# A change to a kernel

A Trainium2 kernel in Tile. Each change is traced through the code before it is run; then its result is given, and at the end why.

## The inputs

From the reference program:

~~~python
D_MODEL = 1024
BATCH = 1
SEQ = 1024
DEPTH = 1
RWKV_HEADS = 8
RWKV_HEAD_DIM = 64
RWKV_WIDTH = RWKV_HEADS * RWKV_HEAD_DIM
DECAY_LORA = 64
AAA_LORA = 64
GATE_LORA = 160
RWKV_SIZES = (RWKV_WIDTH, RWKV_WIDTH, RWKV_WIDTH, DECAY_LORA, AAA_LORA, GATE_LORA)
RWKV_COLS = sum(RWKV_SIZES)
RWKV_GN_EPS = 64e-5
LRU_WIDTH = 512
LRU_BLOCKS = 8
LRU_BLOCK_DIM = LRU_WIDTH // LRU_BLOCKS
CONV_WIDTH = 4
LRU_C = 8.0
ATTN_HEAD_DIM = 64
DILATION_PAIRS = ((128, 1), (512, 4), (2048, 16))
N_GROUPS = len(DILATION_PAIRS)
HEADS_PER_GROUP = 4
ATTN_HEADS = N_GROUPS * HEADS_PER_GROUP
ATTN_WIDTH = ATTN_HEADS * ATTN_HEAD_DIM
ATTN_OUT_WIDTH = HEADS_PER_GROUP * ATTN_HEAD_DIM
BLK = 128
N_BUCKETS = 32
MAX_DISTANCE = 2048
NEG_INF = -1e30
N_BRANCHES = 3
D_FF = 4 * D_MODEL
RMS_EPS = 1e-6
IN_SIZES = (RWKV_COLS, LRU_WIDTH, LRU_WIDTH, ATTN_WIDTH, ATTN_WIDTH, ATTN_WIDTH, N_BRANCHES * D_MODEL)
D_IN = sum(IN_SIZES)
kernel_name = 'hybrid_rwkv7_rglru_dilated_attn_block'
~~~

The reference program's inputs, by name, type and shape:

~~~text
x: float32 [1, 1024, 1024]
rel_bias: float32 [32, 12]
norm_mix_g: float32 [1, 1024]
w_in: float32 [1, 1024, 8224]
rwkv_mu: float32 [1, 1824]
rwkv_w0: float32 [1, 512]
rwkv_w_up: float32 [1, 64, 512]
rwkv_a0: float32 [1, 512]
rwkv_a_up: float32 [1, 64, 512]
rwkv_g_up: float32 [1, 160, 512]
rwkv_k_k: float32 [1, 512]
rwkv_k_a: float32 [1, 512]
rwkv_r_k: float32 [1, 8, 64]
rwkv_ln_g: float32 [1, 512]
rwkv_ln_b: float32 [1, 512]
proj_a: float32 [1, 512, 1024]
conv_w: float32 [1, 4, 512]
conv_b: float32 [1, 512]
lru_wa: float32 [1, 8, 64, 64]
lru_ba: float32 [1, 512]
lru_wx: float32 [1, 8, 64, 64]
lru_bx: float32 [1, 512]
lru_lambda: float32 [1, 512]
proj_b: float32 [1, 512, 1024]
q_norm_g: float32 [1, 64]
k_norm_g: float32 [1, 64]
proj_c: float32 [1, 256, 1024]
w_out: float32 [1, 1024, 1024]
norm_mlp_g: float32 [1, 1024]
mlp_up: float32 [1, 1024, 4096]
mlp_down: float32 [1, 4096, 1024]
~~~

## The kernel

This version passes the check below. Parts that the changes do not touch are left out, as marked.

~~~python
import math
from contextlib import ExitStack, nullcontext
import numpy as np
import concourse.bass as bass
import concourse.tile as tile
from concourse import mybir
from concourse._compat import with_exitstack
F32 = mybir.dt.float32
F32R = mybir.dt.float32r
AF = mybir.ActivationFunctionType
ALU = mybir.AluOpType
AX = mybir.AxisListType
PSUM = bass.MemoryType.PSUM
DRAM = bass.MemoryType.DRAM
P = 128
T = 1024
D = 1024
KT = D // P
H = 512
DFF = 4096
RW = 512
LW = 512
KAPPA = math.exp(-0.5)
GN_EPS = 64e-5
RMS_EPS = 1e-6
NEG = -1e30
C_R, C_K, C_V, C_W, C_G = 0, 512, 1024, 1536, 1664
C_BX, C_BY, C_Q, C_KK, C_VV, C_Z = 1824, 2336, 2848, 3616, 4384, 5152
DILS = (1, 4, 8)
C_R_COLS = 320
N_BUCKETS = 32
MAX_DISTANCE = 2048
EW = 384
def _bucket(d):
    me = N_BUCKETS // 2
    d = np.maximum(d, 0)
    large = me + (
        np.log(np.maximum(d, 1).astype(np.float32) / np.float32(me))
        / np.float32(math.log(MAX_DISTANCE / me))
        * np.float32(N_BUCKETS - me)
    ).astype(np.int32)
    large = np.minimum(large, N_BUCKETS - 1)
    return np.where(d < me, d, large)
def shape_consts():
# ... lines 45 to 60 left out
    for gi, dil in enumerate(DILS):
        valid = (rel >= 0) & (rel <= 128) if gi < 2 else (rel >= 0) & (rel < 128) & (rel % 2 == 0)
        oh = np.zeros((33, EW), np.float32)
        bk = _bucket(np.maximum(rel, 0) * dil)
# ... lines 65 to 67 left out
    return g, r, a
PAR_ROWS = {}
def _par_layout():
    n = na = 0
    for name, cnt in (
        ("ng", 8), ("cw", 16), ("cb", 4), ("ba", 4), ("bx", 4), ("lam", 4), (None, 0),
        ("mur", 4), ("muk", 4), ("muv", 4), ("muw", 1), ("mug", 2), ("w0", 4), ("a0", 4), ("kk", 4), ("ka", 4),
        ("rk", 4), ("lng", 4), ("lnb", 4), ("qg", 1), ("kg", 1), ("mg", 8),
    ):
        if name is None:
            na = n
            continue
        PAR_ROWS[name] = n
        n += cnt
    return na, n
N_PAR_A, N_PAR = _par_layout()
def inv_sqrt(nc, dst, src, scale, eps, v, y, t):
    V = nc.vector
    V.tensor_scalar(v, src, scale, eps, ALU.mult, ALU.add)
    nc.scalar.activation(y, v, AF.Sqrt)
    V.reciprocal(y, y)
    V.tensor_tensor(t, y, y, ALU.mult)
    V.tensor_tensor(t, t, v, ALU.mult)
    V.tensor_scalar(t, t, -0.5, 1.5, ALU.mult, ALU.add)
    V.tensor_tensor(dst, y, t, ALU.mult)
def spread(S, dst, src):
    for h in range(2):
        s = src(h)
        n = dst.shape[1]
        S.dma_start(dst[64 * h : 64 * h + 64, :], bass.AP(tensor=s.tensor, offset=s.offset, ap=[[0, 64], [1, n]]))
@with_exitstack
def hybrid_block(ctx, tc, io, out, dbg=None):
    nc = tc.nc
    V, A, G, S, PE = nc.vector, nc.scalar, nc.gpsimd, nc.sync, nc.tensor
    dbg = dbg or {}
    cp = ctx.enter_context(tc.tile_pool(name="cp", bufs=1))
    wp = ctx.enter_context(tc.tile_pool(name="wp", bufs=1))
    dr = ctx.enter_context(tc.tile_pool(name="dr", bufs=1, space=DRAM))
    pg = ctx.enter_context(tc.tile_pool(name="pg", bufs=2, space=PSUM))
    pw = ctx.enter_context(tc.tile_pool(name="pw", bufs=1, space=PSUM))
    def psum(tag, bufs, name):
        return pw.tile([P, 512], F32, tag=tag, name=name, bufs=bufs)
    ya_d = dr.tile([RW, T], F32, name="ya_d")
    yb_d = dr.tile([LW, T], F32, name="yb_d")
    yc_d = dr.tile([P, T], F32, name="yc_d")
    eb_d = dr.tile([3, 12, EW], F32, name="eb_d")
    bias_d = dr.tile([3, 4, P, EW], F32, name="bias_d")
    ss_d = dr.tile([3, 8, T], F32, name="ss_d")
    rk_d = dr.tile([3, 64, P], F32, name="rk_d")
    cw_d = dr.tile([2, 3, 16, P], F32, name="cw_d")
    v_d = dr.tile([3, 8, P, 256], F32, name="v_d")
    qk_d = dr.tile([3, 2, 2, P, T], F32, name="qk_d")
    io = dict(io)
    io["st_d"] = dr.tile([3, 2, 32, P], F32, name="st_d")
    io["mg_d"] = [dr.tile([KT, P, T], F32, name=f"mg{b}_d") for b in range(2)]
    hpool = tc.tile_pool(name="hT", bufs=1)
    hp = hpool.__enter__()
    hh_t = hp.tile([P, KT, T], F32R, name="hh")
    hl_t = hp.tile([P, KT, T], F32R, name="hl")
    n1 = tc.tile_pool(name="n1", bufs=2)
    np1 = n1.__enter__()
    x2d = io["x"][0]
    xts = []
    def load_x(i):
        xts.append(np1.tile([P, D], F32, tag="xt", name=f"xt{i}", bufs=KT))
        S.dma_start(xts[i], x2d[i * P : (i + 1) * P, :])
    load_x(0)
    cg = cp.tile([P, 258], F32, name="cg")
    S.dma_start(cg, io["c_g"])
    for i in range(1, 4):
        load_x(i)
    ident, ones_blk, headsel = cg[:, 0:128], cg[:, 128:256], cg[:, 256:258]
    par = cp.tile([P, N_PAR], F32, name="par")
    der = cp.tile([P, 64], F32, name="der")
    sst = cp.tile([P, 3, 2, 2, 2, 8], F32, name="sst")
    V.memset(der[:, 63:64], 1.0)
    A.activation(der[:, 63:64], der[:, 63:64], AF.Sqrt)
    rows = lambda ap: ap.rearrange("o (r c) -> (o r) c", c=P)
    def load_pars(name, n0, n1, srcs, engine):
        stg = np1.tile([n1 - n0, P], F32, name=f"stg_{name}")
        V.memset(stg, 0.0)
        for key, off, ap in srcs:
            r0 = PAR_ROWS[key] - n0
            engine.dma_start(stg[r0 : r0 + ap.shape[0], off : off + ap.shape[1]], ap)
        def finish():
            pps = pg.tile([P, 512], F32, tag="g", name=f"pps_{name}")
            PE.transpose(pps[:, : n1 - n0], stg, ident[: n1 - n0, : n1 - n0])
            V.tensor_copy(par[:, n0:n1], pps[:, : n1 - n0])
        return finish
    mu = io["rwkv_mu"]
    load_pars("n", 0, 8, [("ng", 0, rows(io["norm_mix_g"]))], A)()
    lru_pars = load_pars("a", 8, N_PAR_A, [(k, 0, rows(io[n])) for k, n in (
        ("cb", "conv_b"), ("ba", "lru_ba"), ("bx", "lru_bx"), ("lam", "lru_lambda"))]
        + [("cw", 0, io["conv_w"].rearrange("o j (r c) -> (o j r) c", c=P))], G)
    def pc(key, i=0, n=P):
        return par[0:n, PAR_ROWS[key] + i : PAR_ROWS[key] + i + 1]
    def prange(key, n):
        return par[:, PAR_ROWS[key] : PAR_ROWS[key] + n]
    def omu(i, n=P):
        return der[0:n, i : i + 1]
    def tiny_rsqrt(pool, dst, src, scale, eps, shape, nm, bufs=2):
        tmp = [pool.tile(shape, F32, tag=f"rs_{t}", name=f"rs{t}_{nm}", bufs=bufs) for t in "vyt"]
        inv_sqrt(nc, dst, src, scale, eps, *tmp)
    def load_w(src, shape, nm):
        raw = wp.tile(shape, F32, tag="wraw", name=f"wr_{nm}", bufs=2)
        S.dma_start(raw, src)
        hi = wp.tile(shape, F32R, tag="whi", name=f"wh_{nm}", bufs=3)
        lo = wp.tile(shape, F32R, tag="wlo", name=f"wl_{nm}", bufs=3)
        A.copy(hi, raw)
        G.tensor_tensor(lo, raw, hi, ALU.subtract)
        return hi, lo
    def mm3(ps, pairs, first=True, last=True):
        n = len(pairs)
        for i, (lh, ll, rh, rl) in enumerate(pairs):
            PE.matmul(ps, lh, rh, start=first and i == 0, stop=False)
            PE.matmul(ps, lh, rl, start=False, stop=False)
            PE.matmul(ps, ll, rh, start=False, stop=last and i == n - 1)
    def load_cols(w2d, c0, n, nm):
        return load_w(w2d[:, c0 : c0 + n].rearrange("(k p) c -> p k c", p=P), [P, KT, n], nm)
    def gemm_pieces(w2d, c0, n, hh, hl, nm, evac, w=None):
        hi, lo = w or load_cols(w2d, c0, n, nm)
        for hf in range(2):
            ps = pg.tile([P, 512], F32, tag="g", name=f"g_{nm}_{hf}")
            mm3(ps[:n, :], [(hi[:, k, :], lo[:, k, :], hh[hf][:, k, :], hl[hf][:, k, :]) for k in range(KT)])
            evac(ps, hf)
            yield
    def norm_tile(pool, xt, nm, bufs=2):
        xn = pool.tile([P, D], F32, tag="nxn", name=f"xn_{nm}", bufs=bufs)
        ss = pool.tile([P, 1], F32, tag="nss", name=f"ss_{nm}", bufs=2)
        rs = pool.tile([P, 1], F32, tag="nrs", name=f"rs_{nm}", bufs=2)
        A.activation(xn, xt, AF.Square, accum_out=ss)
        tiny_rsqrt(pool, rs, ss, 1.0 / D, RMS_EPS, [P, 1], nm)
        V.tensor_scalar(xn, xt, rs, None, ALU.mult)
        return xn
    def norm_split(xns, gkey, hh, hl, ks, nm):
        for k in ks:
            ps = psum("w", 2, f"nt_{nm}{k}")
            for i in range(4):
                PE.transpose(ps[:, i * P : (i + 1) * P], xns[i][:, k * P : (k + 1) * P], ident)
            gcol = pc(gkey, k)
            last = A.activation(hh[:, k, :], ps, AF.Copy, scale=gcol)
            V.scalar_tensor_tensor(hl[:, k, :], ps, gcol, hh[:, k, :], ALU.mult, ALU.subtract)
        return last
    w_in = io["w_in"][0]
    hh, hl = ([t[:, :, hf * H : hf * H + H] for hf in range(2)] for t in (hh_t, hl_t))
    pieces = lambda c0, n, nm, evac, w=None: gemm_pieces(w_in, c0, n, hh, hl, nm, evac, w)
    gemm = lambda *args: [None for _ in pieces(*args)]
    def norm_half(hf):
        xns = [norm_tile(np1, xts[i], f"m{i}", 4) for i in range(4 * hf, 4 * hf + 4)]
        return norm_split(xns, "ng", hh[hf], hl[hf], range(KT), f"m{hf}")
    w0 = {(0, x): load_cols(w_in, c, P, f"w0{x}") for x, c in enumerate((C_BX, C_BY))}
    for i in range(4, KT):
        load_x(i)
    norm_half(0)
    def late_pars():
        load_pars("b", N_PAR_A, N_PAR, [("mur", 0, rows(mu[:, 0:1664])), ("mug", 0, mu[:, 1664:1824].rearrange("o (r c) -> (o r) c", c=80))]
            + [(k, 0, rows(io[n])) for k, n in (
                ("w0", "rwkv_w0"), ("a0", "rwkv_a0"), ("kk", "rwkv_k_k"), ("ka", "rwkv_k_a"), ("lng", "rwkv_ln_g"), ("lnb", "rwkv_ln_b"), ("mg", "norm_mlp_g"))]
            + [("rk", 0, io["rwkv_r_k"].rearrange("o (r h) c -> (o r) (h c)", h=2))]
            + [(k, o, io[n]) for k, n in (("qg", "q_norm_g"), ("kg", "k_norm_g")) for o in (0, 64)], S)()
        V.tensor_scalar(der[:, 0:15], prange("mur", 15), -1.0, 1.0, ALU.mult, ALU.add)
        V.tensor_scalar(der[:, 15:19], prange("kk", 4), -1.0, None, ALU.mult)
        V.tensor_scalar(der[:, 19:23], prange("ka", 4), -1.0, 1.0, ALU.mult, ALU.add)
        V.scalar_tensor_tensor(der[:, 23:24], pc("qg"), 0.125, pc("kg"), ALU.mult, ALU.mult)
        for j, key in enumerate(("w0", "a0", "ka", "kk")):
            V.tensor_scalar(der[:, 24 + 4 * j : 28 + 4 * j], prange(key, 4), 0.5, None, ALU.mult)
    if "no_lru" not in dbg:
        lru(tc, io, dbg, pieces, psum, pc, der, yb_d, lambda: norm_half(1), w0, lru_pars)
        bias_tiles(tc, io, psum, eb_d, bias_d)
    else:
        norm_half(1)
        lru_pars()
        bias_tiles(tc, io, psum, eb_d, bias_d)
    late_pars()
    if "hT" in dbg:
        S.dma_start(dbg["hT"][0], hh_t.bitcast(F32))
        S.dma_start(dbg["hT"][1], hl_t.bitcast(F32))
    n1.__exit__(None, None, None)
    with tc.tile_pool(name="vp", bufs=1) as vp:
        values = attn_values(tc, io, hh_t, hl_t, load_w, mm3, pg, vp, v_d)
        qks = attn_qk(tc, pieces, vp, pg, qk_d, cg, sst, ss_d, rk_d)
        if "no_rwkv" not in dbg:
            rwkv(tc, io, dbg, gemm, pieces, psum, pc, omu, der, cg, ya_d, tiny_rsqrt, values, qks)
        for f in (values, qks):
            for _ in f:
                pass
    ths, yc, pws = {}, [], []
    def load_pc(m):
        raw = wp.tile([P, 2, 256], F32, tag="wraw", name=f"p2r{m}", bufs=2)
        S.dma_start(raw, io["proj_c"][0][:, m * P : (m + 2) * P].rearrange("(k p) c -> p k c", p=P))
        wh = gt.tile([P, 2, 256], F32R, tag="pwh", name=f"p2h{m}", bufs=1)
        wl = gt.tile([P, 2, 256], F32R, tag="pwl", name=f"p2l{m}", bufs=1)
        A.copy(wh, raw)
        G.tensor_tensor(wl, raw, wh, ALU.subtract)
        return wh, wl
    gt_p = tc.tile_pool(name="gt", bufs=1)
    gt = gt_p.__enter__()
    gy = gt
    gy_p = tc.tile_pool(name="gy", bufs=1)
    gy2 = gy_p.__enter__()
    zs = gate_c_z(tc, pieces, gt, ths)
    def fills():
        yield from gate_ab(tc, io, pieces, pg, gt, gy2, wp, ya_d, yb_d, load_w, mm3)
        for cc in range(2):
            yc.append([gt.tile([P, T], F32R, tag=t, name=f"{t}2{cc}", bufs=2) for t in ("yh", "yl")])
        raw = wp.tile([P, T], F32, tag="wraw", name="yr2", bufs=2)
        S.dma_start(raw, yc_d)
        A.copy(yc[0][0], raw)
        V.tensor_tensor(yc[0][1], raw, yc[0][0], ALU.subtract)
        pws.append(load_pc(0))
        for _ in range(4):
            next(zs)
            yield
    fill = fills() if "mixers_only" not in dbg else iter(())
    if "no_attn" not in dbg:
        attention(tc, io, dbg, psum, der, cg, yc_d, yc, bias_d, sst, rk_d, cw_d, v_d, qk_d, fill)
    for _ in fill:
        pass
    gy_p.__exit__(None, None, None)
    if "mixers_only" in dbg:
        gt_p.__exit__(None, None, None)
        hpool.__exit__(None, None, None)
        return
    mp = tc.tile_pool(name="mh", bufs=1, side="right")
    mhp = mp.__enter__()
    mhi, mlo = ([[mhp.tile([P, H], F32R, name=f"{nm}{k}{hf}") for hf in range(2)] for k in range(KT)] for nm in ("mhi", "mlo"))
    last = gates_c(tc, io, psum, gt, zs, ths, mhi, mlo, yc, load_pc, pws[0], mm3)
    gt_p.__exit__(None, None, None)
    hpool.__exit__(None, None, None)
    tail(tc, io, last, dbg, psum, pg, mp, mhi, mlo, load_w, mm3, gemm_pieces, norm_tile, norm_split, out)
def attn_values(tc, io, hh, hl, load_w, mm3, pg, wp, v_d):
    nc = tc.nc
    A, S = nc.scalar, nc.sync
    w_in = io["w_in"][0]
    for g, dil in enumerate(DILS):
        wv = [load_w(w_in[512 * q : 512 * q + 512, C_VV + 256 * g : C_VV + 256 * g + 256].rearrange("(k p) c -> p k c", p=P),
                     [P, 4, 256], f"wv{g}{q}") for q in range(2)]
        sub = lambda t, k: t[:, k, :].rearrange("p (i r) -> p r i", r=dil)
        for s in range(8):
            if dil == 1:
                sel = lambda t, k: t[:, k, s * P : (s + 1) * P]
            elif dil == 4:
                sel = lambda t, k: sub(t, k)[:, s // 2, (s % 2) * P : (s % 2 + 1) * P]
            else:
                sel = lambda t, k: sub(t, k)[:, s, :]
            ps = pg.tile([P, 512], F32, tag="g", name=f"v{g}{s}")
            mm3(ps[:, 0:256], [(sel(hh, k), sel(hl, k), wv[k // 4][0][:, k % 4, :], wv[k // 4][1][:, k % 4, :]) for k in range(KT)])
            vo = wp.tile([P, H], F32, tag="vo", name=f"vo{g}{s}", bufs=4)
            A.copy(vo[:, 0:256], ps[:, 0:256])
            S.dma_start(v_d[g, s], vo[:, 0:256])
            yield
def attn_qk(tc, pieces, wp, pg, qk_d, cg, sst, ss_d, rk_d):
    nc = tc.nc
    V = nc.vector
    ident = cg[:, 0:128]
    hsel = wp.tile([P, 2], F32R, name="hsel")
    nc.gpsimd.tensor_copy(hsel, cg[:, 256:258])
    for g in range(3):
        for cc in range(2):
            for x, c0 in ((0, C_Q), (1, C_KK)):
                def ev(ps, hf, g=g, cc=cc, x=x):
                    dil = DILS[g]
                    n = H // dil
                    zo = wp.tile([P, dil, n], F32, tag="vo", name=f"zo{g}{cc}{x}{hf}", bufs=4)
                    nc.scalar.copy(zo.rearrange("p r i -> p i r"), ps.rearrange("p (i r) -> p i r", r=dil))
                    nc.sync.dma_start(qk_d[g, x, cc].rearrange("p (r i) -> p r i", r=dil)[:, :, hf * n : hf * n + n], zo)
                    sqh = wp.tile([P, H], F32R, tag="vo", name=f"zqh{g}{cc}{x}{hf}", bufs=4)
                    sql = wp.tile([P, H], F32R, tag="vo", name=f"zql{g}{cc}{x}{hf}", bufs=4)
                    sq = wp.tile([P, H], F32, tag="vo", name=f"zsq{g}{cc}{x}{hf}", bufs=4)
                    zf = zo.rearrange("p r i -> p (r i)")
                    nc.scalar.activation(sqh, zf, AF.Square)
                    nc.vector.tensor_tensor(sq, zf, zf, ALU.mult)
                    nc.gpsimd.tensor_tensor(sql, sq, sqh, ALU.subtract)
                    ps = pg.tile([P, 512], F32, tag="g", name=f"zss{g}{cc}{x}{hf}")
                    nc.tensor.matmul(ps[0:2, :], hsel, sqh, start=True, stop=False)
                    nc.tensor.matmul(ps[0:2, :], hsel, sql, start=False, stop=True)
                    nc.vector.tensor_copy(sq[0:2, :], ps[0:2, :])
                    o = ss_d[g, 4 * cc + 2 * x : 4 * cc + 2 * x + 2, :].rearrange("h (r i) -> h r i", r=dil)
                    nc.sync.dma_start(o[:, :, hf * n : hf * n + n], sq[0:2, :].rearrange("h (r i) -> h r i", r=dil))
                yield from pieces(c0 + 256 * g + P * cc, P, f"z{x}{g}{cc}", ev)
        tmp = wp.tile([64, 4, P], F32, tag="vo", name=f"rq{g}", bufs=4)
        r = tmp[:, 0, :]
        nc.sync.dma_start(r, ss_d[g].rearrange("c (s t) -> (c s) t", t=P))
        inv_sqrt(nc, r, r, 1.0 / 64, RMS_EPS, *(tmp[:, i, :] for i in range(1, 4)))
        nc.sync.dma_start(rk_d[g], r)
        ps = pg.tile([P, 512], F32, tag="g", name=f"rkt{g}")
        nc.tensor.transpose(ps[:, 0:64], r, ident[0:64, 0:64])
        V.tensor_copy(sst[:, g, :, :, :, :].rearrange("p c x h s -> p (c x h s)"), ps[:, 0:64])
def rwkv(tc, io, dbg, gemm, pieces, psum, pc, omu, der, cg, ya_d, tiny_rsqrt, values, qks):
    nc = tc.nc
    V, A, G, S, PE = nc.vector, nc.scalar, nc.gpsimd, nc.sync, nc.tensor
    ident, ones_blk, headsel = cg[:, 0:128], cg[:, 128:256], cg[:, 256:258]
    half = [slice(0, 64), slice(64, 128)]
    with tc.tile_pool(name="rc", bufs=1) as rc, tc.tile_pool(name="rf", bufs=2) as rf, tc.tile_pool(
        name="ru", bufs=2
    ) as ru, tc.tile_pool(name="rt", bufs=2) as rt, tc.tile_pool(name="rd", bufs=2, space=DRAM) as rd:
        cr = rc.tile([P, C_R_COLS], F32, name="cr")
# ... lines 365 to 370 left out
        rst = rc.tile([P, 256], F32, name="rst")
        V.memset(rst, 1.0)
        V.memset(rst[:, 0::64], 0.0)
        wau = rc.tile([P, RW], F32, name="wau")
        S.dma_start(wau[0:64, :], io["rwkv_w_up"][0])
        S.dma_start(wau[64:128, :], io["rwkv_a_up"][0])
        gu = rc.tile([80, 2, RW], F32, name="gu")
        S.dma_start(gu, io["rwkv_g_up"][0].rearrange("(j p) c -> p j c", p=80))
        uvts = [rc.tile([P, 2, 2, 2, 64], F32, name=f"uvt{b}") for b in range(2)]
        x32ts = [rc.tile([P, 2, P], F32, name=f"x32t{b}") for b in range(2)]
        ltos = [rc.tile([P, 2, P], F32, name=f"lto{b}") for b in range(2)]
        for t in (*uvts, *x32ts, *ltos):
            G.memset(t, 0.0)
        zl = rc.tile([P, 16], F32, name="zl")
        def shift_evac(dst, mui, mucol, n, zi):
            def ev(ps, hf):
                f = dst(hf)
                A.activation(f, ps[:n, :], AF.Copy, scale=omu(mui, n))
                V.scalar_tensor_tensor(f[:, 1:H], ps[:n, 0 : H - 1], mucol, f[:, 1:H], ALU.mult, ALU.add)
                if hf == 0:
                    V.tensor_copy(zl[:n, zi : zi + 1], ps[:n, H - 1 : H])
                else:
                    V.scalar_tensor_tensor(f[:, 0:1], zl[:n, zi : zi + 1], mucol, f[:, 0:1], ALU.mult, ALU.add)
            return ev
        wa = rc.tile([P, T], F32, name="wa")
        xg = rc.tile([80, 2, T], F32, name="xg")
        def lora():
            gemm(C_W, P, "xwa", shift_evac(lambda hf: wa[:, hf * H : hf * H + H], 12, pc("muw"), P, 12))
            for j in range(2):
                gemm(C_G + 80 * j, 80, f"xg{j}",
                     shift_evac(lambda hf, j=j: xg[:, j, hf * H : hf * H + H], 13 + j, pc("mug", j, 80), 80, 13 + j))
            for hf in range(2):
                sl = slice(hf * H, hf * H + H)
                A.activation(wa[0:64, sl], wa[0:64, sl], AF.Tanh)
                A.activation(xg[:, :, sl], xg[:, :, sl], AF.Sigmoid)
        fs, pins, dpins = {}, [], []
        def stream(nm, p):
            c0, mi = {"k": (C_K, 4), "r": (C_R, 0), "v": (C_V, 8)}[nm]
            def dst(hf):
                f = rf.tile([P, H], F32, tag=f"f{nm}", name=f"f{nm}{p}{hf}", bufs=4 if nm == "v" else 2)
                fs[(nm, p, hf)] = f
                return f
            return pieces(c0 + P * p, P, f"{nm}{p}", shift_evac(dst, mi + p, pc("mu" + nm, p), P, mi + p))
# ... lines 414 to 416 left out
        def phase_a(n):
# ... lines 418 to 422 left out
            t512 = lambda tag, bufs=1: ru.tile([P, H], F32, tag=tag, name=f"{tag}_{u}", bufs=bufs)
# ... lines 424 to 439 left out
            rn2 = ru.tile([P, 4, 2], F32, tag="rn2", name=f"rn2_{u}")
# ... lines 441 to 450 left out
            wc = ru.tile([P, 8], F32, tag="wc", name=f"wc_{u}")
            V.tensor_copy(wc, en.rearrange("p (c t) -> p c t", t=64)[:, :, 63])
            ar = ru.tile([P, 4, 4, 64], F32, tag="ar", name=f"ar_{u}")
            bk = ru.tile([P, 4, 4, 64], F32, tag="bk", name=f"bk_{u}")
# ... lines 455 to 458 left out
            lt = ru.tile([P, 2, 4, 64], F32, tag="lt", name=f"lt_{u}")
# ... lines 460 to 467 left out
            x16t = ru.tile([P, 8, 64], F32, tag="x16t", name=f"x16t_{u}")
            G.tensor_tensor(x16t, lt.rearrange("p h i t -> p (h i) t"), m_b.unsqueeze(1).to_broadcast([P, 8, 64]), ALU.mult)
            lc = ru.tile([P, 8, 16], F32, tag="lc", name=f"lc_{u}", bufs=1)
            V.tensor_reduce(lc, x16t.rearrange("p m (b t) -> p m t b", t=16), AX.X, ALU.add)
            ltd = rd.tile([8, 8, 16, 16], F32, tag="ltd", name=f"ltd_{u}")
            S.dma_start(ltd.rearrange("m b s t -> (b s) m t"), lc)
            gs = ru.tile([64, 16, 16], F32, tag="gs", name=f"gs_{u}", bufs=1)
            S.dma_start(gs.rearrange("p s t -> p (s t)"), ltd.rearrange("m b s t -> (m b) (s t)"))
            gx = ru.tile([64, 16, 16], F32, tag="gx", name=f"gx_{u}", bufs=1)
            gt = ru.tile([64, 64], F32, tag="gt", name=f"gt_{u}", bufs=1)
# ... lines 478 to 485 left out
            gxd = rd.tile([8, 8, 16, 16], F32, tag="gxd", name=f"gxd_{u}")
            S.dma_start(gxd.rearrange("m b s t -> (m b) (s t)"), gx.rearrange("p s t -> p (s t)"))
            xc = ru.tile([P, 8, 16], F32, tag="lc", name=f"xc_{u}", bufs=1)
# ... lines 489 to 492 left out
            units[n] = dict(rn2=rn2, wc=wc, ar=ar, bk=bk, lt=lt, x16t=x16t, xc=xc, x16=ru.tile([P, 8, 64], F32, tag="x16", name=f"x16_{u}"), fv=fv,
                            ysb=ru.tile([P, 4, 2, 64], F32, tag="ysb", name=f"ysb_{u}"),
                            st=ru.tile([P, 4, 2, 6], F32, tag="st", name=f"st_{u}", bufs=1),
                            mv=ru.tile([P, 4, 2, 2], F32, tag="mv", name=f"mv_{u}", bufs=1))
        def phase_a2(n):
            d = units[n]
            x16t, xc, x16 = d["x16t"], d["xc"], d["x16"]
            with tc.issue_after(dpins[-1].ins) if dpins else nullcontext():
                V.tensor_tensor(x16t.rearrange("p m (b t) -> p m b t", t=16), xc.unsqueeze(2).to_broadcast([P, 8, 4, 16]),
                                m_b.rearrange("p (b t) -> p b t", t=16).unsqueeze(1).to_broadcast([P, 8, 4, 16]), ALU.mult)
                V.transpose(x16.rearrange("p m t -> p (m t)"), x16t.rearrange("p m t -> p (m t)"))
        def phase_b(n, i, state):
# ... lines 505 to 512 left out
            PE.transpose(pt[:, 384:512], d["fv"][:, ti], ident)
            pins.append(mm)
            rz = rt.tile([P, 2, 2, 64], F32, tag="rz", name=f"rz_{w}")
            A.copy(rz[:, :, 1, :], v2(pt[:, 0:128]))
            bkt = rt.tile([P, 2, P], F32, tag="bkt", name=f"bkt_{w}")
# ... lines 518 to 521 left out
            ws = rt.tile([P, 2, 2, P], F32, tag="ws", name=f"ws_{w}")
            for h in range(2):
                hs = half[h]
                pw_ = psum("w", 2, f"wm_{w}{h}")
                for c in range(2):
                    PE.matmul(pw_[:, c * P : (c + 1) * P], bk[hs, i, 2 * c : 2 * c + 2, :].rearrange("p x t -> p (x t)"),
                              ar[hs, i, 1:3, :] if c == 0 else ar[hs, i, 0::3, :], start=True, stop=True)
                V.tensor_tensor(ws[:, h, :, :], v2(pw_[:, 0:256]), m_w.unsqueeze(1).to_broadcast([P, 2, P]), ALU.mult)
            lto = ltos[(4 * n + i) % 2]
# ... lines 531 to 537 left out
            qq = rt.tile([P, 2, 64], F32, tag="qq", name=f"qq_{w}", bufs=1)
# ... lines 539 to 555 left out
            z1 = rt.tile([P, 2, 2, 64], F32, tag="z1", name=f"z1_{w}", bufs=1)
# ... lines 557 to 564 left out
            for h in range(2):
                for c in range(2):
                    r = half[1 - c]
                    o = uvt[r, h, c, :, :].rearrange("p x d -> p (x d)")
                    if c == 0:
                        A.activation(o, pz[r, P * h : P * h + P], AF.Copy, scale=rn2[r, i, h : h + 1])
                    else:
                        V.tensor_scalar(o, pz[r, P * h : P * h + P], rn2[r, i, h : h + 1], None, ALU.mult)
            pb = [psum(f"ac{h}", 1, f"ac_{w}{h}") for h in range(2)]
# ... lines 574 to 578 left out
            rs = rt.tile([P, 2, P], F32, tag="rs", name=f"rs_{w}", bufs=1)
            dpins.append(V.tensor_tensor(v2(rs[:, 1, :]), v2(pb[1][:, 256:384]), i64.unsqueeze(1).to_broadcast([P, 2, 64]), ALU.add))
            V.tensor_tensor(rs[:, 0, :], pb[0][:, 256:384], ar[:, i, 2:4, :].rearrange("p c t -> p (c t)"), ALU.add)
            for c in range(2):
# ... lines 583 to 588 left out
                ns = rt.tile([P, 64], F32, tag="state", name=f"s_{w}{c}", bufs=3)
# ... lines 590 to 602 left out
        def phase_c(n):
            d = units.pop(n)
            p, hf = n // 2, n % 2
            u = f"{p}{hf}"
            sl = slice(hf * H, hf * H + H)
            cs = slice(p * P, (p + 1) * P)
            ysb, mv = d["ysb"], d["mv"]
            rk = ru.tile([P, H], F32, tag="sq", name=f"rk_{u}", bufs=1)
            for c in range(2):
                V.scalar_tensor_tensor(v44(rk)[:, :, c, :], d["ar"][:, :, 2 + c, :], pc("rk", p), d["bk"][:, :, 3 * c, :], ALU.mult, ALU.mult)
            ps = psum("w", 2, f"bo_{u}")
            PE.matmul(ps, ones_blk, rk, start=True, stop=True)
            ya = ru.tile([P, H], F32, tag="ec", name=f"ya_{u}", bufs=1)
            V.tensor_tensor(ya, ps, d["fv"], ALU.mult)
            rstd = ru.tile([P, 8], F32, tag="rstd", name=f"rstd_{u}", bufs=1)
            tiny_rsqrt(ru, rstd, mv.rearrange("p i h s -> p (i h) s")[:, :, 1], 1.0, GN_EPS, [P, 8], f"gn{u}")
            pt = psum("w", 2, f"yt_{u}")
            for i in range(4):
                for h in range(2):
                    V.tensor_scalar(ysb[:, i, h, :], ysb[:, i, h, :], mv[:, i, h, 0:1], rstd[:, 2 * i + h : 2 * i + h + 1],
                                    ALU.subtract, ALU.mult)
                PE.transpose(pt[:, i * P : (i + 1) * P], ysb[:, i, :, :].rearrange("p h d -> p (h d)"), ident)
            V.scalar_tensor_tensor(ya, pt, pc("lng", p), ya, ALU.mult, ALU.add)
            ps = psum("w", 2, f"g_{u}")
            for j in range(2):
                PE.matmul(ps, gu[:, j, cs], xg[:, j, sl], start=j == 0, stop=j == 1)
            V.scalar_tensor_tensor(ya, ya, pc("lnb", p), ps, ALU.add, ALU.mult)
            S.dma_start(ya_d[cs, sl], ya)
        def streams(p):
            for nm in "krv":
                yield from stream(nm, p)
        def take(it, n):
            for _ in range(n):
                next(it, None)
        lora()
        take(streams(0), 7)
        phase_a(0)
        phase_a2(0)
        st = None
        for n in range(8):
            p = n // 2
            if n % 2 == 0:
                st = None
                nxt = streams(p + 1) if p < 3 else iter(())
            for i in range(4):
                st = phase_b(n, i, st)
                if i == 0 and n < 7:
                    phase_a(n + 1)
                if i == 1 and n > 0:
                    phase_c(n - 1)
                if i == 1 and n < 7:
                    phase_a2(n + 1)
                if n % 2 == 0 and p < 3:
                    take(nxt, (2, 1, 2, 2)[i])
                else:
                    if n < 6:
                        take(values, 2)
                    take(qks, 1 if n < 6 or i % 2 == n % 2 else 2)
        phase_c(7)
        with tc.issue_after(pins[-1].ins):
            take(qks, 2)
        if "ya" in dbg:
            for p in range(4):
                S.dma_start(dbg["ya"][p * P : (p + 1) * P, :], ya_d[p * P : (p + 1) * P, :])
def lru(tc, io, dbg, pieces, psum, pc, der, yb_d, second_half, w0, lru_pars):
    nc = tc.nc
    V, A, G, S, PE = nc.vector, nc.scalar, nc.gpsimd, nc.sync, nc.tensor
    with tc.tile_pool(name="lc", bufs=1) as lc, tc.tile_pool(name="lu", bufs=2) as lu:
        zxs, gels, its = {}, {}, {}
        def start(c, x):
            if x == 0:
                zx = zxs[c] = lu.tile([P, T + 3], F32, tag="zx", name=f"zx{c}", bufs=2)
                V.memset(zx[:, 0:3], 0.0)
                its[(c, 0)] = pieces(C_BX + P * c, P, f"bx{c}", lambda ps, hf: A.copy(zx[:, 3 + hf * H : 3 + hf * H + H], ps), w0.get((c, 0)))
            else:
                gel = gels[c] = lu.tile([P, T], F32, tag="gel", name=f"gel{c}", bufs=2)
                its[(c, 1)] = pieces(C_BY + P * c, P, f"by{c}",
                                     lambda ps, hf: A.activation(gel[:, hf * H : hf * H + H], ps, AF.Gelu_apprx_tanh), w0.get((c, 1)))
        for key in ((0, 0), (0, 1), (1, 0)):
            start(*key)
            next(its[key])
        last = second_half()
        lru_pars()
        wg = {}
        for key in ("wa", "wx"):
            w = lc.tile([P, 4, P], F32, name=f"lru_{key}")
            G.memset(w, 0.0)
            src = io[f"lru_{key}"][0].rearrange("(c h) i j -> h i c j", h=2)
            for h in range(2):
                S.dma_start(w[64 * h : 64 * h + 64, :, 64 * h : 64 * h + 64], src[h])
            wg[key] = w
        tl = lambda nm: lc.tile([P, 4], F32, name=f"lt_{nm}")
        lam = tl("lam")
        for i in range(4):
            V.tensor_copy(lam[:, i : i + 1], pc("lam", i))
        e, s, s2, q, sp = tl("e"), tl("s"), tl("s2"), tl("q"), tl("sp")
        V.scalar_tensor_tensor(e, lam, -1.0, lam, ALU.mult, ALU.max)
        with tc.issue_after(last.ins):
            A.activation(e, e, AF.Exp, scale=-1.0)
        V.tensor_scalar(s, e, 2.0, None, ALU.add)
        V.reciprocal(s, s)
        V.tensor_tensor(s, s, e, ALU.mult)
        V.tensor_tensor(s2, s, s, ALU.mult)
        V.memset(q, 1.0 / 19.0)
        for k in range(17, 0, -2):
            V.tensor_tensor(q, q, s2, ALU.mult)
            V.tensor_scalar(q, q, 1.0 / k, None, ALU.add)
        V.tensor_tensor(q, q, s, ALU.mult)
        V.tensor_scalar(sp, lam, -1.0, 0.0, ALU.mult, ALU.max)
        V.scalar_tensor_tensor(sp, q, 2.0, sp, ALU.mult, ALU.add)
        spp, spn = tl("spp"), tl("spn")
        V.tensor_scalar(spp, sp, 8.0, None, ALU.mult)
        V.tensor_scalar(spn, sp, -8.0, None, ALU.mult)
        for c in range(4):
# ... lines 717 to 722 left out
            xc = lu.tile([P, T], F32, tag="xc", name=f"xc{c}", bufs=1)
# ... lines 724 to 727 left out
            for key, bk in (("wa", "ba"), ("wx", "bx")):
                gt[key] = lu.tile([P, T], F32, tag="g" + key, name=f"g{key}{c}", bufs=1)
# ... lines 730 to 734 left out
            th = lu.tile([P, T], F32, tag="th", name=f"th{c}", bufs=1)
            A.activation(th, gt["wa"], AF.Tanh, scale=spp[:, c : c + 1])
            aa = lu.tile([P, T], F32, tag="laa", name=f"laa{c}", bufs=1)
# ... lines 738 to 747 left out
            yb = lu.tile([P, T], F32, tag="yb", name=f"yb{c}", bufs=1)
# ... lines 749 to 752 left out
def attention(tc, io, dbg, psum, der, cg, yc_d, yc, bias_d, sst, rk_d, cw_d, v_d, qk_d, fill):
    nc = tc.nc
    V, A, G, S, PE = nc.vector, nc.scalar, nc.gpsimd, nc.sync, nc.tensor
    ident, headsel = cg[:, 0:128], cg[:, 256:258]
    gcol = der[:, 23:24]
    with tc.tile_pool(name="ac", bufs=1) as ac, tc.tile_pool(name="au", bufs=2) as au:
        zt, rqks, vts, biases, stats, ogs, pins = {}, {}, {}, {}, {}, {}, []
        def load(cc, g):
            for x in range(2):
                z = zt[(cc, g, x)] = au.tile([P, T], F32, tag=f"z{x}", name=f"z{x}_{g}{cc}", bufs=2)
                S.dma_start(z, qk_d[g, x, cc])
        def prep(cc, g):
            u = f"{g}{cc}"
            bias = biases[(cc, g)] = au.tile([P, 2, 256], F32, tag="bias", name=f"bias{u}", bufs=2)
# ... lines 767 to 770 left out
            for hf in range(2):
                rb = au.tile([P, H], F32, tag="bc", name=f"rb{u}{hf}")
# ... lines 773 to 775 left out
            stats[(cc, g)] = au.tile([P, 2, 2, 8], F32, tag="stat", name=f"stat{u}", bufs=4)
        def tiles(cc, g, sp, po):
# ... lines 778 to 780 left out
            bias, stat = biases[(cc, g)], stats[(cc, g)]
            los = [0 if (dil == 1 and s > 0) or (dil == 4 and s % 2 == 1) else 128 for s in (2 * sp, 2 * sp + 1)]
            for h in range(2):
                hs = slice(64 * h, 64 * h + 64)
                pl = psum("s", 2, f"l{u}{sp}{h}")
                lg = au.tile([P, 2, 256], F32, tag="lg", name=f"lg{u}{sp}{h}")
                nm = au.tile([P, 2], F32, tag="nm", name=f"nm{u}{sp}{h}")
                for q in range(2):
                    s, lo = 2 * sp + q, los[q]
                    mm = PE.matmul(pl[:, 256 * q + lo : 256 * q + 256], q_[hs, s * P : (s + 1) * P],
                              kn[hs, s * P + lo - 128 : (s + 1) * P], start=True, stop=True)
                    V.scalar_tensor_tensor(lg[:, q, lo:256], pl[:, 256 * q + lo : 256 * q + 256], rqk[:, 8 * h + s : 8 * h + s + 1],
                                           bias[:, h, lo:256], ALU.mult, ALU.add)
                pins.append(mm)
                if los[0] == los[1]:
                    V.tensor_reduce(stat[:, 0, h, 2 * sp : 2 * sp + 2], lg[:, :, los[0] : 256], AX.X, ALU.max)
                else:
                    for q in range(2):
                        V.tensor_reduce(stat[:, 0, h, 2 * sp + q : 2 * sp + q + 1], lg[:, q, los[q] : 256], AX.X, ALU.max)
# ... lines 800 to 804 left out
                ptS = au.tile([P, 2, 2, P], F32, tag="ptS", name=f"ptS{u}{sp}{h}")
# ... lines 806 to 809 left out
                if los[0] == los[1]:
                    b0 = los[0] // 128
                    A.copy(ptS[:, :, b0:2, :], p4[:, :, b0:2, :])
                else:
                    for q in range(2):
                        b0 = los[q] // 128
# ... lines 816 to 823 left out
        def combine_rows(cc, g):
# ... lines 825 to 827 left out
            st32 = au.tile([32, P], F32, tag="st32", name=f"st32{g}{cc}", bufs=1)
            V.tensor_copy(st32, ps[0:32, 0:P])
            S.dma_start(io["st_d"][g, cc], st32)
            for x in range(2):
                t = rows[(cc, g, x)] = ac.tile([16, P], F32, tag=f"row{g}{x}", name=f"row{g}{x}{cc}")
# ... lines 833 to 836 left out
        def combine(cc):
            E = V if cc else G
# ... lines 839 to 841 left out
            small = lambda nm: ac.tile([16, P], F32, tag=nm, name=f"{nm}{cc}")
# ... lines 843 to 846 left out
            for g in range(3):
                c = row[(0, 0)] if g == 0 else small(f"cw{g}")
                E.tensor_tensor(as_nat(c, g), nat(row[(g, 0)], g), as_nat(mx, g), ALU.subtract)
                A.activation(c, c, AF.Exp)
                cw.append(c)
            den = mx
            for g in range(3):
                E.tensor_tensor(as_nat(t, g) if g else den, as_nat(cw[g], g) if g else cw[0], nat(row[(g, 1)], g) if g else row[(0, 1)], ALU.mult)
                if g > 0:
                    E.tensor_tensor(den, den, t, ALU.add)
# ... lines 857 to 860 left out
            for hf in range(2):
                sl = slice(hf * H, hf * H + H)
                y = ac.tile([P, H], F32, tag="y", name=f"yc{cc}{hf}")
                for g, dil in enumerate(DILS):
                    cb = au.tile([P, H], F32, tag="bc", name=f"cb{cc}{hf}{g}")
# ... lines 866 to 868 left out
                    else:
                        t = au.tile([P, H], F32, tag="lg", name=f"yt{cc}{hf}{g}")
# ... lines 871 to 873 left out
                if cc == 0:
                    S.dma_start(yc_d[:, sl], y)
                elif yc:
                    A.copy(yc[1][0][:, sl], y)
                    V.tensor_tensor(yc[1][1][:, sl], y, yc[1][0][:, sl], ALU.subtract)
# ... lines 879 to 882 left out
        def filler(n, lag=6):
            nonlocal owed
            owed += n
            while owed >= 1:
                owed -= 1
                with tc.issue_after(pins[-lag].ins) if len(pins) >= lag else nullcontext():
                    next(fill, None)
        load(*units[0])
# ... lines 891 to 893 left out
        for n, (cc, g) in enumerate(units):
            ogs[(cc, g)] = ac.tile([P, T], F32, tag=f"og{g}", name=f"og{g}{cc}", bufs=2 if g == 0 else 1)
            vt = vts[(cc, g)] = au.tile([P, 8, P], F32, tag="vt", name=f"vt{g}{cc}", bufs=1)
            S.dma_start(vt, v_d[g, :, :, cc * P : (cc + 1) * P].rearrange("s p c -> p s c"))
            for sp in range(4):
# ... lines 899 to 901 left out
                V.tensor_copy(ogs[(cc, g)][:, sp * 256 : (sp + 1) * 256], po[:, 0:256])
                if sp == 0 and n > 0 and n + 1 < 6:
                    load(*units[n + 1])
                if sp == 1 and n + 1 < 6:
                    prep(*units[n + 1])
                if sp == 2 and n == 3:
                    combine(0)
            combine_rows(cc, g)
        filler(7, 1)
        combine(1)
def bias_tiles(tc, io, psum, eb_d, bias_d):
    nc = tc.nc
    V, S, PE = nc.vector, nc.sync, nc.tensor
    with tc.tile_pool(name="eb", bufs=1) as ab:
        ce = ab.tile([33, 3 * EW], F32, name="ce")
        S.dma_start(ce, io["c_e"])
        rb = ab.tile([33, 12], F32, name="rb")
        nc.gpsimd.memset(rb, 1.0)
        S.dma_start(rb[0:32, :], io["rel_bias"])
        eb = ab.tile([12, 3, EW], F32, name="eb")
# ... lines 922 to 929 left out
def gate_ab(tc, io, pieces, pg, gt, gy2, wp, ya_d, yb_d, load_w, mm3):
    nc = tc.nc
    V, A, G, S = nc.vector, nc.scalar, nc.gpsimd, nc.sync
    steps = [(b, m) for b in (1, 0) for m in range(KT)]
    ys, wts, ths = {}, {}, {}
    def z_steps(b, m):
        def ev(ps, hf):
            th = ths[(b, m, hf)] = gt.tile([P, H], F32, tag="th", name=f"th{b}{m}{hf}", bufs=4)
            A.activation(th, ps, AF.Tanh, scale=0.5)
        yield from pieces(C_Z + b * D + m * P, P, f"zg{b}{m}", ev)
    def load_y(b):
        for k in range(4):
            raw = wp.tile([P, T], F32, tag="wraw", name=f"yr{b}{k}", bufs=2)
            S.dma_start(raw, (yb_d if b else ya_d)[k * P : (k + 1) * P, :])
            pool = gt if k < 2 else gy2
            h = pool.tile([P, T], F32R, tag="yh", name=f"yh{b}{k}", bufs=2)
            l = pool.tile([P, T], F32R, tag="yl", name=f"yl{b}{k}", bufs=2)
            A.copy(h, raw)
            (G if k % 2 else V).tensor_tensor(l, raw, h, ALU.subtract)
            ys[(b, k)] = (h, l)
    def proj_steps(b, m):
        if m % 2 == 0:
            w = io["proj_b" if b else "proj_a"][0][:, m * P : (m + 2) * P]
            wts[b] = load_w(w.rearrange("(k p) c -> p k c", p=P), [P, 4, 256], f"p{b}{m}")
        if m == 0:
# ... lines 955 to 957 left out
        for hf in range(2):
            sl = slice(hf * H, hf * H + H)
            th = ths.pop((b, m, hf))
            if b == 0:
                tb = gt.tile([P, H], F32, tag="tb", name=f"tb{m}{hf}", bufs=2)
                S.dma_start(tb, io["mg_d"][0][m, :, sl])
            ps = pg.tile([P, 512], F32, tag="g", name=f"pj{b}{m}{hf}")
# ... lines 965 to 975 left out
def gate_c_z(tc, pieces, gt, ths):
    for m in range(KT):
        def ev(ps, hf):
            th = ths[(m, hf)] = gt.tile([P, H], F32, tag="th", name=f"th2{m}{hf}", bufs=4)
            tc.nc.scalar.activation(th, ps, AF.Tanh, scale=0.5)
        yield from pieces(C_Z + 2 * D + m * P, P, f"zg2{m}", ev)
def gates_c(tc, io, psum, gt, zs, ths, mhi, mlo, yc, load_pc, pw, mm3):
    nc = tc.nc
    V, A, G, S = nc.vector, nc.scalar, nc.gpsimd, nc.sync
    for m in range(KT):
        if m % 2 == 0:
            wh, wl = pw if m == 0 else load_pc(m)
        ms = slice((m % 2) * P, (m % 2 + 1) * P)
        for hf in range(2):
            sl = slice(hf * H, hf * H + H)
            th = ths.pop((m, hf))
            tb = gt.tile([P, H], F32, tag="tb", name=f"tb2{m}{hf}", bufs=2)
            last = S.dma_start(tb, io["mg_d"][1][m, :, sl])
# ... lines 994 to 1001 left out
def tail(tc, io, last, dbg, psum, pg, mh_pool, mhi, mlo, load_w, mm3, gemm_pieces, norm_tile, norm_split, out):
    nc = tc.nc
    V, A, G, S = nc.vector, nc.scalar, nc.gpsimd, nc.sync
    x2d, outd = io["x"][0], out[0]
    with tc.tile_pool(name="x2", bufs=1) as xp:
        x2 = xp.tile([P, 8, D], F32, name="x2")
# ... lines 1008 to 1010 left out
        hh, hl = ([xp.tile([P, KT, H], F32R, name=f"{nm}0")] for nm in ("hh2", "hl2"))
        n2 = tc.tile_pool(name="n2", bufs=2)
        np2 = n2.__enter__()
        xns = {}
        for n in range(4):
# ... lines 1016 to 1018 left out
            for i in range(8):
                ps = psum("s", 2, f"wo{n}{i}") if i % 2 else pg.tile([P, 512], F32, tag="g", name=f"wo{n}{i}")
# ... lines 1021 to 1023 left out
                if n == 3:
                    xns[i] = norm_tile(np2, x2[:, i, :], f"f{i}", 8)
                    if i in (5, 6):
                        norm_split([xns[q] for q in range(4)], "mg", hh[0], hl[0], range(4 * i - 20, 4 * i - 16), "f0")
        mh_pool.__exit__(None, None, None)
        if "x2" in dbg:
            for i in range(8):
                S.dma_start(dbg["x2"][i * P : (i + 1) * P, :], x2[:, i, :])
        with tc.tile_pool(name="h2", bufs=1, side="right") as h2:
            hh.append(h2.tile([P, KT, H], F32R, name="hh21"))
            hl.append(h2.tile([P, KT, H], F32R, name="hl21"))
            def second_half():
                norm_split([xns[q] for q in range(4, 8)], "mg", hh[1], hl[1], range(KT), "f1")
                n2.__exit__(None, None, None)
            second_half()
            with tc.tile_pool(name="wd", bufs=1) as wd, tc.tile_pool(name="mu", bufs=2) as mu:
                us = {}
                def up(f):
                    uh = mu.tile([P, T], F32R, tag="uh", name=f"uh{f}", bufs=4)
                    ul = mu.tile([P, T], F32R, tag="ul", name=f"ul{f}", bufs=4)
                    def ev(ps, hf):
                        sl = slice(hf * H, hf * H + H)
                        r = mu.tile([P, H], F32, tag="r", name=f"r{f}{hf}")
                        A.activation(r, ps, AF.Relu)
                        A.activation(uh[:, sl], r, AF.Square)
                        V.tensor_tensor(r, r, r, ALU.mult)
                        G.tensor_tensor(ul[:, sl], r, uh[:, sl], ALU.subtract)
                    [None for _ in gemm_pieces(io["mlp_up"][0], f * P, P, hh, hl, f"up{f}", ev)]
                    us[f] = (uh, ul)
                def down(c):
                    ws = []
                    for f in (2 * c, 2 * c + 1):
                        raw = wd.tile([P, D], F32, tag="draw", name=f"dr{f}", bufs=2)
                        S.dma_start(raw, io["mlp_down"][0][f * P : (f + 1) * P, :])
                        h = wd.tile([P, D], F32R, tag="dhi", name=f"dh{f}", bufs=4)
                        l = wd.tile([P, D], F32R, tag="dlo", name=f"dl{f}", bufs=4)
                        A.copy(h, raw)
                        G.tensor_tensor(l, raw, h, ALU.subtract)
                        ws.append((h, l))
                    for i in range(8):
                        ts_ = slice(i * P, (i + 1) * P)
# ... lines 1065 to 1078 left out
_INS = ['x', 'rel_bias', 'norm_mix_g', 'w_in', 'rwkv_mu', 'rwkv_w0', 'rwkv_w_up', 'rwkv_a0', 'rwkv_a_up', 'rwkv_g_up',
# ... lines 1080 to 1082 left out
def kernel(**inputs):
# ... lines 1084 to 1089 left out
    for name, a in given.items():
        arrays[f"in_{name}_dram"] = a
        io[name] = nc.dram_tensor(f"in_{name}_dram", a.shape, mybir.dt.from_np(a.dtype), kind="ExternalInput").ap()
    out = nc.dram_tensor("out_0_dram", (1, T, D), F32, kind="ExternalOutput").ap()
# ... lines 1094 to 1098 left out
~~~

## The check

Each version is built for the chip and then run in the instruction-level simulator with its race detector on. The run must end, and the outputs must be finite and agree with the reference within bounds. A version can fail by a data race, a semaphore race, a deadlock, NaN or inf, wrong values, a read of memory that it has not written, or a refusal by the build. The simulator fills memory that was never written with NaN and refuses most reads of bytes that still belong to an earlier tile. Tile gives a tile its slot at its first write; tiles of one tag take their slots in the order in which the code first writes them, while other ready work may be reordered; a deadlock over slots is found when the kernel is built.

## Change 1, to the kernel above

~~~diff
--- before.py
+++ after.py
@@ -120,6 +120,9 @@
     io = dict(io)
     io["st_d"] = dr.tile([3, 2, 32, P], F32, name="st_d")
     io["mg_d"] = [dr.tile([KT, P, T], F32, name=f"mg{b}_d") for b in range(2)]
+    n_w, w3 = [0], []
+    w3p = tc.tile_pool(name="w3", bufs=1, side="right")
+    w3.append(w3p.__enter__())
     hpool = tc.tile_pool(name="hT", bufs=1)
     hp = hpool.__enter__()
     hh_t = hp.tile([P, KT, T], F32R, name="hh")
@@ -171,8 +174,10 @@
     def load_w(src, shape, nm):
         raw = wp.tile(shape, F32, tag="wraw", name=f"wr_{nm}", bufs=2)
         S.dma_start(raw, src)
-        hi = wp.tile(shape, F32R, tag="whi", name=f"wh_{nm}", bufs=3)
-        lo = wp.tile(shape, F32R, tag="wlo", name=f"wl_{nm}", bufs=3)
+        n_w[0] += 1
+        pool, bufs = (w3[-1], 1) if w3 and n_w[0] % 3 == 0 else (wp, 2)
+        hi = pool.tile(shape, F32R, tag="whi", name=f"wh_{nm}", bufs=bufs)
+        lo = pool.tile(shape, F32R, tag="wlo", name=f"wl_{nm}", bufs=bufs)
         A.copy(hi, raw)
         G.tensor_tensor(lo, raw, hi, ALU.subtract)
         return hi, lo
@@ -243,6 +248,8 @@
         S.dma_start(dbg["hT"][0], hh_t.bitcast(F32))
         S.dma_start(dbg["hT"][1], hl_t.bitcast(F32))
     n1.__exit__(None, None, None)
+    w3.pop()
+    w3p.__exit__(None, None, None)
     with tc.tile_pool(name="vp", bufs=1) as vp:
         values = attn_values(tc, io, hh_t, hl_t, load_w, mm3, pg, vp, v_d)
         qks = attn_qk(tc, pieces, vp, pg, qk_d, cg, sst, ss_d, rk_d)
@@ -260,6 +267,7 @@
         A.copy(wh, raw)
         G.tensor_tensor(wl, raw, wh, ALU.subtract)
         return wh, wl
+    w3.append(ctx.enter_context(tc.tile_pool(name="w4", bufs=1, side="right")))
     gt_p = tc.tile_pool(name="gt", bufs=1)
     gt = gt_p.__enter__()
     gy = gt
~~~

### Trace

1. The hunks in order.
   - Hunk 1 adds counter `n_w`, list `w3`, and right-side pool `w3` (bufs=1), opened before `hT`.
   - Hunk 2 changes `load_w`. Tags `whi`/`wlo` in `wp` go from 3 slots to 2, and every third call uses `w3[-1]` with one slot if the list is not empty.
   - Hunk 3 pops the list and closes `w3p` after `n1` closes and before `vp` opens.
   - Hunk 4 appends pool `w4` (right side, one slot per tag) after the `vp` block.
   - No shape, PSUM bank or explicit semaphore changes.

2. Space. The largest weight tiles are `[P, 8, 128]` and `[P, 4, 256]`, so a slot takes 4 KiB per partition. `wp` gives up 4 KiB for `whi` and 4 KiB for `wlo`, 8 KiB in all. `w3` or `w4` adds the same 8 KiB back while it is open. Between hunks 3 and 4 the total is 8 KiB lower, so there is no net growth at any point.

3. Pool nesting. Does closing `w3p` while `hT` stays open break a stack order? `w3` sits on the right side and `hT` on the left. On the right, `w3` is gone before `w4` opens. `mh` and `h2` open above `w4` and close before `ctx` does. The order holds.

4. First region, list filled.
   - `w0` makes calls 1 and 2, for (0,0) and (0,1), both in `wp`.
   - `start(1, 0)` then `next` makes call 3, where 3 % 3 == 0, so it goes to `w3`.
   - Three weight pairs are live across `second_half()`, and they sit in wp slot 0, wp slot 1 and the w3 slot. Three slots are enough there.
   - The loop over `c` in `lru` is partly left out, so its later interleaving is not judged.

5. New names. `hi` and `lo` are written by `A.copy(hi, raw)` and `G.tensor_tensor(lo, ...)` before any matmul reads them. All of these operands are in SBUF, which both engines may reach. The GPSIMD subtract touches no PSUM. Legal.

6. Middle region. After `w3.pop()` the list is `[]`, so `if w3 and ...` is false for every call. Each `load_w` takes `(wp, 2)`, two slots per tag where there were three. Can more than two pairs be live here? `attn_values` builds `wv = [load_w(...) for q in range(2)]`, and each of its eight `s` steps reads both through `wv[k // 4]` for k = 0..7. Both pairs therefore stay live until the matmuls of s = 7.

7. Who else calls `load_w` during those eight steps?
   - `lora()` runs its gemms to the end one after another, one pair each.
   - In n = 0, `take(nxt, (2, 1, 2, 2)[i])` runs streams only; `values` has not started.
   - In n = 1, i = 0 the else branch runs `take(values, 2)`, which loads wv00 and wv01 and issues s = 0 and s = 1. Then comes `take(qks, 1 ...)`.
   - The first `next` of `qks` enters `pieces(c0 + ..., "z000", ev)` with `w=None`, so `load_cols` runs and asks for a third `whi` and a third `wlo`.
   - Steps s = 2 and 3 come at i = 1, and s = 6 and 7 only at i = 3.

8. Could reordering free a slot? The `A.copy` into z000's `hi` needs the slot of wv00 or wv01, or of an older stream tile. By step 6 the two `wp` slots are exactly wv00 and wv01, since both had to be written first and s = 0 and 1 read them. Their release waits for the matmuls of s = 7. Those are independent of z000 in data, so could they run early? Each values step allocates `pg.tile(..., tag="g")`, and `gemm_pieces` takes its `ps` from the same tag. Tiles of one tag are first written in code order: values s0, s1, then `g_z000_0`, then `zss` in `ev`, and only afterwards s2 to s7. The first write of `g_z000_0` is `PE.matmul(ps, lh, rh, start=...)`, which reads z000's `hi`.

9. The cycle closes. z000 `hi` waits for the wv00 release, which waits for s = 7. That step's `g` tile waits behind `g_z000_0`, which waits for z000 `hi`. `wlo` forms the same ring. With three slots the z000 pair took the third slot and the ring did not exist. The left-out parts of `phase_a` and `phase_b` cannot release wv00, whose readers are all printed. The cycle does not depend on schedule.

10. Last region. `w4` is in place, so the counter spreads calls over 2 + 1 slots again. Call order in `gate_ab` is partly left out and not judged; it lies after the fault anyway.

11. Weighing. Space, nesting, operands and first writes hold up. The slot shortage between the pop and the append is certain, and it is met when slots are allotted during the build. The forecast is a deadlock at n = 1, i = 0.

Verdict before the run: it deadlocks (chance of passing: 4 in 100).

### Result

The version deadlocked.

~~~text
DeadlockException: Deadlock detected!
Tile wh_z000_2629 (needed by I-2631, InstTensorCopy from kernel.py::181) is waiting for a slot of tag 'whi' of pool 'wp' (bufs=2); all of that tag's slots are held by wh_wv00_2559, wh_wv01_2565.
Tile wr_k2_3514 (needed by I-3515, InstDMACopy from kernel.py::176) is waiting for a slot of tag 'wraw' of pool 'wp' (bufs=2); all of that tag's slots are held by wr_z000_2627, wr_z100_3060.
Tile gx_21_5171 (needed by I-5173, InstMemset from kernel.py::486) is waiting for a slot of tag 'gx' of pool 'ru' (bufs=1); all of that tag's slots are held by gx_20_4216.
If the tiles on a line above must be live at the same time, raise bufs= for their tag or give some of them another tag.
  line 1102, in kernel: with tile.TileContext(nc, schedule_with_timeline_sim=True) as tc:
~~~

## Trying a fix

Step 9 found it: `wh_z000` waits for a `whi` slot of `wp` (bufs=2), held by `wh_wv00` and `wh_wv01`. The `wraw` and `gx` lines follow likely from that stall. A repair must finish all eight values steps before z000 loads; this order keeps the freed 8 KiB.

~~~diff
--- before.py
+++ after.py
@@ -665,6 +665,8 @@
                 else:
                     if n < 6:
-                        take(values, 2)
-                    take(qks, 1 if n < 6 or i % 2 == n % 2 else 2)
+                        take(values, 4 if i < 2 else 0)
+                        take(qks, 0 if i < 2 else 2)
+                    else:
+                        take(qks, 1 if i % 2 == n % 2 else 2)
         phase_c(7)
         with tc.issue_after(pins[-1].ins):
~~~

For n = 1, 3 and 5 the eight values steps now fall at i = 0 and 1, and two whole z pieces at i = 2 and 3. Every slot wait then points to matmuls earlier in the code, so two pairs suffice. Totals per n, space and the count in `n_w` are unchanged. The risk is a fault that this one hid in the `w4` region, where left-out lines of `gate_ab` and `tail` decide which pairs overlap. Chance of passing: 83 in 100.

The patched version passed the check.

The run confirms the reordering for the check (the patched version was not run on a chip). It cures the cycle and keeps every hunk, giving up the interleaving of values and qk steps in n = 1, 3 and 5. "A repair must finish" is too strong: a third slot would also do. "Every slot wait" is too: `wraw` slots wait for the copy and subtract. The `gx` link rests on left-out lines.

## Why change 1 failed

Tiles of one tag are first written in code order, so when all of a tag's slots are held, the release of at least one of them must not depend on work queued behind the tile that wants a slot. Here the order in tag `g` comes from `take(values, 2)` followed by `take(qks, 1 ...)`. Before the change `bufs=3` protected these lines; afterwards `w3.pop()` left two slots for this region.

On a chip. The build stops while the instructions are being ordered, so no program exists and nothing reaches a chip.

The trace in hindsight. The cause was reached as well as the outcome. Steps 6 to 8 and the `hi` ring of step 9 decided it, and they hold. Step 9's `wlo` ring is not in the message, which names the `whi` wait, and "the same ring" is not exact. The first write of `g_z000_0` reads only `hi`, so a wait for `wlo` alone would close one tile later in tag `g`, at `zss`, which needs the finished sums of z000. The patched version settles the space and pool nesting of steps 2 and 3 and the unjudged left-out loops of steps 4 and 10, as far as the check goes. Step 9's remark on three slots agrees with the kernel that passed.

To carry over. When a change lowers `bufs` for a tag or moves some of its slots to another pool, count for each region the tiles live at once, interleaved generators included. Then follow the first-write order of every other tag that their users share, to see whether the holders can still be released.
